# Two-branch attention layer with gated merge and feed-forward, prompt and sample

A Trainium2 kernel in raw Bass, and a series of changes to it. Each change is traced through the code, then its result is given.

The kernel runs 1024 prompt tokens and 64 sample tokens through input projections, two attention branches, a gated merge, an output projection and a feed-forward block. The sync engine loads weight chunks into the two slots of `w_raw`, the scalar and vector engines split each chunk into a high and a low part, and the tensor engine sums three products of high and low parts into `ps`. The branch `SWA` takes two trips and the branch `FOX` four; in each, the tensor engine makes scores and outputs, the vector engine takes maxima and normalises, and the scalar engine applies the exponential. What follows runs over two token groups, and the pool engine stores cache rows and the output tiles held in the two slots of `yn`. Order between engines comes from named semaphores, many with thresholds that grow with the trip number `it`, the unit, the chunk or the tile.

## The inputs

The reference program's inputs, by name, type and shape:

~~~text
x_prompt: float32 [1, 1024, 1024]
x_sample: float32 [1, 64, 1024]
cache_swa_k: float32 [1, 1, 128, 2, 64]
cache_swa_v: float32 [1, 1, 128, 2, 64]
cache_fox_k: float32 [1, 1, 2048, 8, 64]
cache_fox_v: float32 [1, 1, 2048, 8, 64]
cache_fox_logf: float32 [1, 1, 2048, 8]
g_mix: float32 [1, 1024]
w_in: float32 [1, 1024, 4360]
b_in: float32 [1, 4360]
rel_bias: float32 [32, 8]
sinks: float32 [1, 8]
w_oa: float32 [1, 512, 1024]
w_ob: float32 [1, 512, 1024]
w_out: float32 [1, 1024, 1024]
g_ffn: float32 [1, 1024]
w_gu: float32 [1, 1024, 5632]
w_down: float32 [1, 2816, 1024]
g_final: float32 [1024]
~~~

## The kernel

This version passes the check below. Parts that the changes do not touch are left out, as marked.

~~~python
from contextlib import ExitStack
import concourse.bass as bass
from concourse import mybir
F32 = mybir.dt.float32
F32R = mybir.dt.float32r
ALU = mybir.AluOpType
ACT = mybir.ActivationFunctionType
AX_X = mybir.AxisListType.X
P = 128
D = 1024
KD = D // P
SEQ, DEC, PAST = 1024, 64, 2048
T = SEQ + DEC
NPT = SEQ // P
NT = NPT + 1
HD = 64
CHUNK, WINDOW = 64, 128
FF = 2816
NFF = FF // P
EPS = 1e-6
NEG = -1e30
LOWEST = -3e38
SCALE = HD ** -0.5
N_BUCKETS, MAX_DISTANCE = 32, 128
QA, KA, VA, QB, KB, VB = 0, 4, 5, 6, 10, 14
NZ = 18
F_OFF = NZ * P
GATE_A = F_OFF + 8
GATE_B = GATE_A + D
N_IN = GATE_B + D
THIRDS = [(0, 384), (384, 768), (768, T)]
GROUPS = [(0, 4, 0, 512, [(0, 512)]), (4, 5, 512, 576, [(0, 288), (288, 576)])]
NG = 576
REL = 384
CH_B = 0
CH_G = [NZ, NZ + 98]
OFF_C, OFF_D, OFF_E, OFF_F, PER_GROUP = 0, 24, 32, 76, 98
def rows_of(t):
    return P if t < NPT else DEC
class Attention:
# ... lines 41 to 56 left out
def build_program(nc, x_prompt, x_sample, cache_swa_k, cache_swa_v, cache_fox_k, cache_fox_v, cache_fox_logf,
# ... lines 58 to 85 left out
    h_save = nc.dram_tensor("h_save", [2, P, KD, T], F32, kind="Internal").ap()
    negc_d = nc.dram_tensor("negc_d", [8, T + PAST], F32, kind="Internal").ap()
    relrow_d = nc.dram_tensor("relrow_d", [8, REL], F32, kind="Internal").ap()
    with ExitStack() as ctx:
# ... lines 90 to 125 left out
        ROW = T * 4
# ... lines 127 to 187 left out
        ps = ctx.enter_context(nc.psum_tensor("ps", [P, 8, 512], F32))
        sems = {}
        def sem(name):
            if name not in sems:
                sems[name] = ctx.enter_context(nc.semaphore(name))
            return sems[name]
# ... lines 194 to 198 left out
        N_SMALL = 11
        def v8(t, s):
            return t[:, s, :].rearrange("p (k n) -> p k n", k=8)
        def v2(t, s):
            return t[:, s, :].rearrange("p (k n) -> p k n", k=2)
        swa_units = []
        for g in range(2):
            for t in range(NT):
                for e in range(2):
                    R = rows_of(t)
# ... lines 209 to 222 left out
        for t in range(NT):
            for e in range(2):
                R = rows_of(t)
# ... lines 226 to 238 left out
        SWA, FOX = Attention(swa_units), Attention(fox_units)
# ... lines 240 to 247 left out
        N_DVE_STAGE = sum(g[0] == "dve" for g in fox_stage)
        N_ACT_STAGE = len(fox_stage) - N_DVE_STAGE
        def staged_before(n, who):
            return sum(g[0] == who for g in fox_stage[:n])
        block = ctx.enter_context(nc.Block())
        @block.sync
        def _(sp):
            def hold():
                sp.sem_inc(sem("sp_hold"), 1)
            def load_chunk(n, slot, parts):
                if not isinstance(n, int) or n >= 2:
                    sp.wait_ge(w_lo_done, n - 1)
                    hold()
                for dst, src in parts:
                    sp.dma_start(dst, src).then_inc(w_landed[slot], 16)
            def cols8(view, slot, c0):
                r = v8(w_raw, slot)
                return [(r[:, 4 * h:4 * h + 4, :], view[:, 4 * h:4 * h + 4, bass.ds(c0, P)]) for h in range(2)]
            def rows2(view, slot, k0, c0):
                r = v2(w_raw, slot)
                return [(r[:, h:h + 1, :], view[:, bass.ds(k0 + h, 1), c0:c0 + 512]) for h in range(2)]
            def cols_ab(slot, j):
                r = v8(w_raw, slot)
                return [(r[:, 0:4, :], w_oa_v[:, :, bass.ds(P * j, P)]), (r[:, 4:8, :], w_ob_v[:, :, bass.ds(P * j, P)])]
            def load_x(t):
                if t >= 2:
                    sp.wait_ge(sem("a_xn_ready"), t - 1)
                src = xp[t] if t < NPT else xs_d
                sp.dma_start(xa[0:rows_of(t), t % 2, :], src).then_inc(sem(f"xa_landed{t % 2}"), 16)
            load_x(0)
            sp.dma_start(gmix_row[:, :], g_mix.broadcast_to([P, D])).then_inc(gmix_landed, 16)
# ... lines 279 to 288 left out
            sp.dma_start(h_save[1], h_lo[:, :, :].bitcast(F32)).then_inc(sem("h_saved"), 16)
            def chunk_c(g, n, slot, kind, j):
                if kind == 0:
                    parts = cols8(w_in_v, slot, GATE_A + P * j)
                elif kind == 1:
                    parts = cols8(w_in_v, slot, GATE_B + P * j)
                else:
                    parts = cols_ab(slot, j)
                load_chunk(n, slot, parts)
            c0 = CH_G[0] + OFF_C
            chunk_c(0, c0, 0, 0, 0)
            chunk_c(0, c0 + 1, 1, 1, 0)
            def load_pair(it, first):
                if first:
                    sp.wait_ge(sem("x_negc_saved"), 16)
                    sp.wait_ge(sem("h_saved"), 32)
                    sp.wait_ge(sem("s_o_ready"), 2 * SWA.n_units)
                else:
                    sp.wait_ge(sem("x_part_done"), (it - 1) * FOX.n_parts + fox_units[2 * NPT]["part0"])
                    hold()
                sp.dma_start(negc_p[:, 0, :], negc_d[bass.ds(2 * it, 1), 0:SEQ].broadcast_to([P, SEQ])) \
                    .then_inc(sem("x_negp_landed"), 16)
                sp.dma_start(negc_p[:, 1, :], negc_d[bass.ds(2 * it + 1, 1), 0:SEQ].broadcast_to([P, SEQ])) \
                    .then_inc(sem("x_negp_landed"), 16)
                if not first:
                    sp.wait_ge(sem("x_stage_pe"), (it - 1) * len(fox_stage) + len(fox_stage))
                    hold()
                sp.dma_start(kc_raw[:, :, :], ck_fox[:, :, bass.ds(P * it, P)]).then_inc(sem("x_kc_landed"), 16)
                if not first:
                    sp.wait_ge(sem("x_part_done"), (it - 1) * FOX.n_parts + FOX.n_parts)
                    hold()
                for e in range(2):
                    sp.dma_start(negc_s[:, e, :],
                                 negc_d[bass.ds(2 * it + e, 1), SEQ:T + PAST].broadcast_to([DEC, PAST + DEC])) \
                        .then_inc(sem("x_negs_landed"), 16)
                if not first:
                    sp.wait_ge(sem("x_o_ready"), (it - 1) * FOX.n_units + FOX.n_units)
                    hold()
                sp.dma_start(vc[:, :, :], cv_fox[:, :, bass.ds(P * it, P)]).then_inc(sem("x_vc_landed"), 16)
            load_pair(0, True)
            with sp.Fori(1, 4) as it:
                load_pair(it, False)
            for g, (t0, nt, tok0, ntok, _) in enumerate(GROUPS):
                b = CH_G[g]
                if g == 0:
                    sp.wait_ge(sem("x_ot_evac"), 4 * FOX.n_tiles)
                    sp.wait_ge(sem("kv_stored"), 16 * (8 + 4 * 4))
                    sp.dma_start(gffn_row[:, :], g_ffn.broadcast_to([P, D])).then_inc(sem("grow_landed"), 16)
                    sp.dma_start(gfin_row[:, :], g_final.rearrange("(a d) -> a d", a=1).broadcast_to([P, D])) \
                        .then_inc(sem("grow_landed"), 16)
                else:
                    chunk_c(g, b, 0, 0, 0)
                    chunk_c(g, b + 1, 1, 1, 0)
                    sp.wait_ge(sem("f0_evac"), 2 * GROUPS[0][1])
                    sp.wait_ge(sem("y_ready0"), GROUPS[0][1])
                for half in range(2):
                    for k in range(2):
                        dst = (hg_hi, hg_lo)[half]
                        sp.dma_start(dst[:, 4 * k:4 * k + 4, 0:ntok].bitcast(F32),
                                     h_save[half, :, 4 * k:4 * k + 4, tok0:tok0 + ntok]).then_inc(sem(f"hg_landed{g}"), 16)
                chunk_c(g, b + 2, 0, 2, 0)
                for kind in range(3):
                    chunk_c(g, b + 3 + kind, (3 + kind) % 2, kind, 1)
                with sp.Fori(1, KD // 2) as i:
                    for q in range(6):
                        chunk_c(g, b + 6 * i + q, q % 2, q % 3, 2 * i + q // 3)
                sp.wait_ge(w_used, b + OFF_D)
                for t in range(nt):
                    src = xp[t0 + t] if t0 + t < NPT else xs_d
                    sp.dma_start(x1[0:rows_of(t0 + t), t, :], src).then_inc(sem(f"x1_landed{g}"), 16)
                for half in range(2):
                    with sp.Fori(0, 2) as i:
                        for q in range(2):
                            load_chunk(b + OFF_D + 4 * half + 2 * i + q, q, rows2(w_out_v, q, 4 * i + 2 * q, 512 * half))
# ... lines 363 to 365 left out
                for half in range(2):
                    n0 = b + OFF_F + 11 * half
                    with sp.Fori(0, 5) as i:
                        for q in range(2):
                            load_chunk(n0 + 2 * i + q, (half + q) % 2, rows2(w_down_v, (half + q) % 2, 4 * i + 2 * q, 512 * half))
                    load_chunk(n0 + 10, half, rows2(w_down_v, half, 20, 512 * half))
            sp.wait_ge(sem("kv_stored"), 16 * (8 + 4 * 4))
            for g, (_, nt, _, _, _) in enumerate(GROUPS):
                for parity in range(2):
                    sp.wait_ge(sem(f"y_stored{g}{parity}"), 16 * ((nt + 1 - parity) // 2))
        @block.gpsimd
        def _(pool):
            nc.gpsimd.memset(ident[:, :], 0.0).then_inc(sem("pool_fill"), 1)
            nc.gpsimd.memset(anti[:, :], 0.0).then_inc(sem("pool_fill"), 1)
            nc.gpsimd.memset(causal[:, :], 0.0).then_inc(sem("pool_fill"), 1)
            pool.wait_ge(sem("pool_fill"), 3)
# ... lines 382 to 390 left out
            pool.dma_start(bf_rows[:, :], b_in[:, F_OFF:GATE_A].broadcast_to([P, 8])).then_inc(small_landed, 16)
            pool.dma_start(sink_rows[:, :], sinks.broadcast_to([P, 8])).then_inc(small_landed, 16)
            pool.dma_start(wf_raw[:, :, :], w_in_v[:, :, F_OFF:GATE_A]).then_inc(small_landed, 16)
            pool.dma_start(onehot_sb[:, :], onehot).then_inc(small_landed, 16)
            pool.dma_start(relb_sb[:, :], rel_bias).then_inc(small_landed, 16)
            pool.dma_start(clf_sb[:, :, :], clf).then_inc(small_landed, 16)
            pool.dma_start(sk_swa[0:WINDOW - DEC, :], ck_swa[DEC:WINDOW, :]).then_inc(sem("kv_stored"), 16)
            pool.dma_start(sv_swa[0:WINDOW - DEC, :], cv_swa[DEC:WINDOW, :]).then_inc(sem("kv_stored"), 16)
            pool.wait_ge(sem("relrow_ready"), 1)
            pool.dma_start(relrow_d, relrow[:, :]).then_inc(sem("relrow_saved"), 16)
            pool.wait_ge(sem("relrow_saved"), 16)
            for h in range(8):
                pool.dma_start(bias_rev[:, h, :], bass.AP(relrow_d.tensor, h * REL, [[1, P], [1, 256]])) \
                    .then_inc(sem("bias_rev_landed"), 16)
            pool.wait_ge(sem("lf_ready"), 1)
            lf_v = lf[:, :].rearrange("p (t h) -> p t h", h=8)
            pool.dma_start(plf, lf_v[:, 0:NPT, :]).then_inc(sem("kv_stored"), 16)
            pool.dma_start(slf, lf_v[0:DEC, NPT, :]).then_inc(sem("kv_stored"), 16)
            pool.wait_ge(sem("negc_ready"), 2)
            pool.dma_start(negc_d, neglf[:, :]).then_inc(sem("x_negc_saved"), 16)
            pool.wait_ge(sem("x_negc_saved"), 16)
            pool.wait_ge(sem("h_saved"), 32)
            pool.wait_ge(w_used, NZ)
            pool.dma_start(ck_sb[:, :], ck_swa).then_inc(sem("swa_cache_landed"), 16)
            pool.dma_start(va_tok[:, NPT, :], cv_swa).then_inc(sem("swa_cache_landed"), 16)
            pool.wait_ge(sem("s_prep_evac"), 3)
            pool.dma_start(pk_swa, ka_out[:, 0, :]).then_inc(sem("kv_stored"), 16)
            pool.dma_start(sk_swa[WINDOW - DEC:WINDOW, :], ka_out[0:DEC, 1, :]).then_inc(sem("kv_stored"), 16)
            pool.dma_start(pv_swa, va_tok[:, NPT - 1, :]).then_inc(sem("kv_stored"), 16)
            pool.dma_start(sv_swa[WINDOW - DEC:WINDOW, :], va_tok[0:DEC, NPT + 1, :]).then_inc(sem("kv_stored"), 16)
            pool.wait_ge(sem("kv_stored"), 16 * 8)
            mask8 = causal[:, :].unsqueeze(1).broadcast_to([P, NPT, P])
            with pool.Fori(0, 4) as it:
                pool.wait_ge(sem("x_negp_landed"), 32 * it + 32)
                for e in range(2):
                    nc.gpsimd.tensor_tensor(negc_g[:, e, :].rearrange("p (t s) -> p t s", t=NPT),
                                            negc_p[:, e, :].rearrange("p (t s) -> p t s", t=NPT), mask8, ALU.add) \
                        .then_inc(sem("x_masked"), 1)
                pool.wait_ge(sem("x_negs_landed"), 32 * it + 32)
                for e in range(2):
                    nc.gpsimd.tensor_tensor(negc_s[:, e, PAST:PAST + DEC], negc_s[:, e, PAST:PAST + DEC],
                                            causal[0:DEC, 0:DEC], ALU.add).then_inc(sem("x_masked"), 1)
                pool.wait_ge(sem("x_stage_dve"), it * N_DVE_STAGE + N_DVE_STAGE)
                pool.dma_start(pk_fox[:, :, bass.ds(P * it, P)], kb_tok[:, 0:NPT, :]).then_inc(sem("kv_stored"), 16)
                pool.dma_start(sk_fox[:, bass.ds(P * it, P)], kb_tok[0:DEC, NPT, :]).then_inc(sem("kv_stored"), 16)
                pool.dma_start(pv_fox[:, :, bass.ds(P * it, P)], vb_tok[:, 0:NPT, :]).then_inc(sem("kv_stored"), 16)
                pool.dma_start(sv_fox[:, bass.ds(P * it, P)], vb_tok[0:DEC, NPT, :]).then_inc(sem("kv_stored"), 16)
            for g, (t0, nt, _, _, _) in enumerate(GROUPS):
                for t in range(nt):
                    pool.wait_ge(sem(f"y_ready{g}"), t + 1)
                    dst = yp[t0 + t] if t0 + t < NPT else ys
                    pool.dma_start(dst, yn[0:rows_of(t0 + t), t % 2, :]).then_inc(sem(f"y_stored{g}{t % 2}"), 16)
        @block.scalar
        def _(a):
            def split_hi(n, slot):
                m = (n - slot) // 2 if isinstance(n, int) else None
                a.wait_ge(w_landed[slot], 32 * (m + 1) if m is not None else 16 * (n - slot) + 32)
                if not isinstance(n, int) or n >= 2:
                    a.wait_ge(w_used, n - 1)
                nc.scalar.copy(w_hi[:, slot, :], w_raw[:, slot, :]).then_inc(w_hi_done, 1)
            def norm_square(x_ap, junk, R, tag, t):
                nc.scalar.activation(junk, x_ap, ACT.Square, accum_out=stat[0:R, t % 8, 0:1]) \
                    .then_inc(sem(f"{tag}_square"), 1)
            def norm_sqrt(R, tag, t):
                a.wait_ge(sem(f"{tag}_recip"), t + 1)
                nc.scalar.activation(stat[0:R, t % 8, 3:4], stat[0:R, t % 8, 2:3], ACT.Sqrt).then_inc(sem(f"{tag}_rstd"), 1)
            def norm_hi(dst, R, tag, t, c0):
                for q in range(2):
                    a.wait_ge(sem(f"{tag}_turned"), 2 * t + q + 1)
                    nc.scalar.copy(dst[:, 4 * q:4 * q + 4, c0:c0 + R],
                                   ps[:, 6 + q, :].rearrange("p (k c) -> p k c", k=4)[:, :, 0:R]) \
                        .then_inc(sem(f"{tag}_hi"), 1)
            def square_a(t):
                R = rows_of(t)
# ... lines 465 to 499 left out
            def attention(plan, tag, it, sink):
                U = plan.units
                def exp(u):
                    n, R, W = u["n"], u["rows"], u["width"]
                    a.wait_ge(sem(f"{tag}_m_ready"), it * plan.n_units + n + 1)
                    if sink:
                        nc.scalar.activation(sinkexp[0:R, n % 4:n % 4 + 1], u["first"], ACT.Exp,
                                             bias=negm[0:R, n % 4:n % 4 + 1])
                    nc.scalar.activation(sprob[0:R, n % 2, 0:W], sprob[0:R, n % 2, 0:W], ACT.Exp,
                                         bias=negm[0:R, n % 4:n % 4 + 1], accum_out=rowsum[0:R, n % 4:n % 4 + 1]) \
                        .then_inc(sem(f"{tag}_p_ready"), 1)
                def copy_out(u):
                    n, R, nb = u["n"], u["rows"], len(u["v"])
                    if n >= 2:
                        a.wait_ge(sem(f"{tag}_o_ready"), it * plan.n_units + n - 1)
                    for g in range(u["groups"]):
                        b0, b1 = g * u["per_bank"], min((g + 1) * u["per_bank"], nb)
                        bank = 4 + (u["group0"] + g) % 2
                        a.wait_ge(sem(f"{tag}_pt_ready"), it * plan.n_groups + u["group0"] + g + 1)
                        last_rows = u["v"][nb - 1].shape[0]
                        full = b1 if b1 < nb or last_rows == P else b1 - 1
                        if full > b0:
                            ins = nc.scalar.copy(probT[:, n % 2, b0 * R:full * R], ps[:, bank, 0:(full - b0) * R])
                        if full < b1:
                            ins = nc.scalar.copy(probT[0:last_rows, n % 2, full * R:b1 * R],
                                                 ps[0:last_rows, bank, (full - b0) * R:(b1 - b0) * R])
                        ins.then_inc(sem(f"{tag}_pt_evac"), 1)
                exp(U[0])
                for u in U:
                    if u["n"] + 1 < len(U):
                        exp(U[u["n"] + 1])
                    copy_out(u)
            a.wait_ge(sem("h_saved"), 32)
            with a.Fori(0, 2) as it:
                for g in range(2):
                    nc.scalar.mul(qa_cur[:, g, :], zT[:, bass.ds(2 * it + g, 1), :], SCALE).then_inc(sem("s_q_staged"), 1)
                attention(SWA, "s", it, True)
            with a.Fori(0, 4) as it:
                nc.scalar.mul(qb_cur[:, :], zT[:, bass.ds(QB + it, 1), :], SCALE).then_inc(sem("x_q_staged"), 1)
                k = 0
                for n, (who, (dst,), src) in enumerate(fox_stage):
                    if who == "act":
                        a.wait_ge(sem("x_stage_pe"), it * len(fox_stage) + n + 1)
                        nc.scalar.copy(dst, ps[:, 4 + n % 4, :]).then_inc(sem("x_stage_act"), 1)
                attention(FOX, "x", it, False)
            for g, (t0, nt, tok0, ntok, slices) in enumerate(GROUPS):
                b = CH_G[g]
                a.wait_ge(sem("x_ot_evac"), 4 * FOX.n_tiles)
                a.wait_ge(sem("kv_stored"), 16 * (8 + 4 * 4))
                if g == 1:
                    a.wait_ge(sem("f0_evac"), 2 * GROUPS[0][1])
                for k in range(KD):
                    blk = QA + k if k < 4 else QB + k - 4
                    nc.scalar.copy(ab_hi[:, k, 0:ntok], zT[:, blk, tok0:tok0 + ntok]).then_inc(sem(f"ab_hi{g}"), 1)
                def gate(j, which, out):
                    n = (18 if which == 0 else 26) + j
                    bcol = bin_cols[:, bass.ds(n, 1)] if not isinstance(n, int) else bin_cols[:, n:n + 1]
                    for s, (c0, c1) in enumerate(slices):
                        nc.scalar.activation(out[:, c0:c1], ps[:, 2 * (2 * which) + s, 0:c1 - c0], ACT.Sigmoid, bias=bcol) \
                            .then_inc(sem(f"gate{g}"), 1)
                def merged_hi(j):
                    a.wait_ge(sem(f"c{g}_sum"), j + 1)
                    dst = mg_hi[:, bass.ds(j, 1), 0:ntok] if not isinstance(j, int) else mg_hi[:, j, 0:ntok]
                    nc.scalar.copy(dst, tmp_b[:, 0:ntok]).then_inc(sem(f"c{g}_hi"), 1)
                def c_block(j, n, slot, first):
                    split_hi(n + 1, (slot + 1) % 2)
# ... lines 566 to 584 left out
                def square_d(t):
                    R = rows_of(t0 + t)
                    a.wait_ge(sem(f"{tag}_x1"), nt + t + 1)
                    if t >= 2:
                        a.wait_ge(sem(f"{tag}_turned"), 2 * (t - 1))
                    norm_square(x1[0:R, t, :], yn[0:R, t % 2, :], R, tag, t)
                if g == 1:
                    for parity in range(2):
                        a.wait_ge(sem(f"y_stored0{parity}"), 16 * ((GROUPS[0][1] + 1 - parity) // 2))
                square_d(0)
                for t in range(nt):
                    norm_sqrt(rows_of(t0 + t), tag, t)
                    if t + 1 < nt:
                        square_d(t + 1)
                    norm_hi(h2_hi, rows_of(t0 + t), tag, t, P * t)
                def e_block(f, n, par, first):
                    split_hi(n + 1, 1)
# ... lines 602 to 629 left out
                        act_hi(11, 0, 1, False)
                tag = f"y{g}"
                def square_y(t):
                    R = rows_of(t0 + t)
                    a.wait_ge(sem(f"f{g}_evac"), nt + t + 1)
                    if t >= 2:
                        a.wait_ge(sem(f"y_stored{g}{t % 2}"), 16 * (t // 2))
                    norm_square(x1[0:R, t, :], yn[0:R, t % 2, :], R, tag, t)
                square_y(0)
                for t in range(nt):
                    norm_sqrt(rows_of(t0 + t), tag, t)
                    if t + 1 < nt:
                        square_y(t + 1)
        @block.vector
        def _(v):
            def split_lo(n, slot):
                v.wait_ge(w_hi_done, n + 1)
                nc.vector.tensor_tensor(w_lo[:, slot, :], w_raw[:, slot, :], w_hi[:, slot, :].bitcast(F32), ALU.subtract) \
                    .then_inc(w_lo_done, 1)
            def norm_recip(R, tag, t):
# ... lines 650 to 653 left out
                nc.vector.reciprocal(s[:, 2:3], s[:, 1:2]).then_inc(sem(f"{tag}_recip"), 1)
            def norm_scale(dst, x_ap, g_row, R, tag, t):
                v.wait_ge(sem(f"{tag}_rstd"), t + 1)
                nc.vector.scalar_tensor_tensor(out=dst, in0=x_ap, scalar=stat[0:R, t % 8, 3:4], in1=g_row[0:R, :],
                                               op0=ALU.mult, op1=ALU.mult).then_inc(sem(f"{tag}_xn_ready" if tag[0] != "y" else f"y_ready{tag[1]}"), 1)
# ... lines 659 to 669 left out
            for t in range(NT):
                R = rows_of(t)
# ... lines 672 to 687 left out
            nc.vector.tensor_tensor(lg[:, 0:NPT, :], ps[:, 6, 0:NPT * 8].rearrange("p (t h) -> p t h", h=8),
                                    bf_rows[:, :].unsqueeze(1).broadcast_to([P, NPT, 8]), ALU.add).then_inc(sem("lf_step"), 1)
            nc.vector.tensor_tensor(lg[0:DEC, NPT, :], ps[0:DEC, 6, NPT * 8:NT * 8], bf_rows[0:DEC, :], ALU.add) \
                .then_inc(sem("lf_step"), 1)
# ... lines 692 to 721 left out
            v.wait_ge(sem("scan"), 2)
            nc.vector.tensor_copy(rinv[0:8, 0:1], neglf[:, SEQ + PAST + DEC - 1:]).then_inc(sem("negc_ready"), 1)
            v.wait_ge(sem("negc_ready"), 1)
            nc.vector.tensor_scalar(neglf[:, SEQ:], neglf[:, SEQ:], rinv[0:8, 0:1], None, ALU.subtract) \
# ... lines 726 to 730 left out
            v.wait_ge(sem("bias_evac"), 4)
            nc.vector.memset(bias[0:CHUNK, :, WINDOW + CHUNK:256], NEG).then_inc(sem("bias_evac"), 1)
            nc.vector.memset(bias[CHUNK:P, :, 0:CHUNK], NEG).then_inc(sem("bias_evac"), 1)
            with v.Fori(1, NZ // 2) as i:
# ... lines 735 to 740 left out
            for kv in range(2):
                for half in range(2):
                    src = zT[64 * kv:64 * kv + 64, KA, :]
                    nc.vector.tensor_copy(ka_dup[64 * half:64 * half + 64, kv, 0:SEQ], src[:, 0:SEQ]).then_inc(sem("dup"), 1)
                    nc.vector.tensor_copy(ka_dup[64 * half:64 * half + 64, kv, SEQ + WINDOW:], src[:, SEQ:T]).then_inc(sem("dup"), 1)
            for q in range(2):
                v.wait_ge(sem("s_prep_pe"), q + 1)
# ... lines 748 to 751 left out
            nc.vector.tensor_copy(ka_out[0:DEC, 1, :], ps[0:DEC, 6, P:2 * P])
            nc.vector.tensor_copy(ka_out[:, 0, :], ps[:, 6, 2 * P:3 * P]).then_inc(sem("s_prep_evac"), 1)
            v.wait_ge(sem("s_prep_pe"), 4)
            for kv in range(2):
# ... lines 756 to 762 left out
            def attention(plan, tag, it, sink, dst_block):
                U = plan.units
                self_n = [0]
                n_self = plan.n_units * (2 if sink else 1)
                def chained(ins):
                    self_n[0] += 1
                    ins.then_inc(sem(f"{tag}_self"), 1)
                    v.wait_ge(sem(f"{tag}_self"), it * n_self + self_n[0])
                def scores(u):
                    n, R = u["n"], u["rows"]
                    col = 0
                    k = 0
                    for c, piece in enumerate(u["pieces"]):
                        if n >= 2 and c == 0:
                            v.wait_ge(sem(f"{tag}_pt_ready"), it * plan.n_groups + U[n - 2]["group1"])
                        pc = u["piece0"] + c
                        v.wait_ge(sem(f"{tag}_s_ready"), it * plan.n_pieces + pc + 1)
                        v.sem_inc(sem("v_hold"), 1)
                        src = ps[0:R, 2 * (pc % 2):2 * (pc % 2) + 2, :].rearrange("p b c -> p (b c)")
                        for off, w, add in piece["parts"]:
                            nc.vector.tensor_tensor_reduce(
                                out=sprob[0:R, n % 2, col + off:col + off + w], in0=src[:, off:off + w], in1=add,
                                scale=1.0, scalar=u["first"], op0=ALU.add, op1=ALU.max,
                                accum_out=maxpart[0:R, n % 4, k:k + 1]).then_inc(sem(f"{tag}_part_done"), 1)
                            k += 1
                        col += piece["w"]
                    v.wait_ge(sem(f"{tag}_part_done"), it * plan.n_parts + u["part1"])
                    nc.vector.tensor_reduce(negm[0:R, n % 4:n % 4 + 1], maxpart[0:R, n % 4, 0:k], AX_X, ALU.max, negate=True) \
                        .then_inc(sem(f"{tag}_m_ready"), 1)
                def normalise(u):
                    n, R, e = u["n"], u["rows"], u["e"]
                    c = slice(n % 4, n % 4 + 1)
                    v.wait_ge(sem(f"{tag}_o_ready"), it * plan.n_units + n + 1)
                    if sink:
                        chained(nc.vector.tensor_tensor(rowsum[0:R, c], rowsum[0:R, c], sinkexp[0:R, c], ALU.add))
                    chained(nc.vector.reciprocal(rinv[0:R, c], rowsum[0:R, c]))
                    nc.vector.tensor_scalar(o_tok[0:R, (n // 2) % 2, 64 * e:64 * e + 64], ps[0:R, 6, 0:HD], rinv[0:R, c], None,
                                            ALU.mult).then_inc(sem(f"{tag}_o_evac"), 1)
                def turn_back(u):
                    R, tl = u["rows"], u["n"] // 2
                    v.wait_ge(sem(f"{tag}_ot_ready"), it * plan.n_tiles + tl + 1)
                    nc.vector.tensor_copy(zT[:, bass.ds(dst_block(it, u["g"]), 1), P * u["t"]:P * u["t"] + R], ps[:, 7, 0:R]) \
                        .then_inc(sem(f"{tag}_ot_evac"), 1)
                scores(U[0])
                scores(U[1])
                for n in range(len(U)):
                    if n + 2 < len(U):
                        scores(U[n + 2])
                    if n >= 1:
                        normalise(U[n - 1])
                    if n >= 2 and (n - 2) % 2 == 1:
                        turn_back(U[n - 2])
                normalise(U[-1])
                turn_back(U[-1])
            with v.Fori(0, 2) as it:
                nc.vector.tensor_copy(ka_cur[:, :], ka_dup[:, bass.ds(it, 1), :]).then_inc(sem("s_staged"), 1)
                nc.vector.tensor_copy(va_cur[:, 0:NT, :], va_tok[:, 0:NT, bass.ds(HD * it, HD)]).then_inc(sem("s_staged"), 1)
                nc.vector.tensor_copy(va_cur[0:DEC, NT, :], va_tok[0:DEC, NT, bass.ds(HD * it, HD)]).then_inc(sem("s_staged"), 1)
                nc.vector.tensor_copy(bias_cur[:, :, :], bias[:, bass.ds(4 * it, 4), :]).then_inc(sem("s_staged"), 1)
                nc.vector.tensor_copy(sink_cur[:, :], sink_rows[:, bass.ds(4 * it, 4)]).then_inc(sem("s_staged"), 1)
                v.wait_ge(sem("s_staged"), 5 * it + 5)
                v.wait_ge(small_landed, 16 * 8)
                attention(SWA, "s", it, True, lambda i, g: 2 * i + g)
            v.wait_ge(sem("kv_stored"), 16 * 8)
            with v.Fori(0, 4) as it:
                nc.vector.tensor_copy(vb_cur[:, :], zT[:, bass.ds(VB + it, 1), :]).then_inc(sem("x_staged"), 1)
                nc.vector.tensor_copy(kb_cur[:, :], zT[:, bass.ds(KB + it, 1), :]).then_inc(sem("x_staged"), 1)
                v.wait_ge(sem("kv_stored"), 16 * 8 + 64 * it)
                for n, (who, (dst,), src) in enumerate(fox_stage):
                    if who == "dve":
                        R = dst.shape[0]
                        v.wait_ge(sem("x_stage_pe"), it * len(fox_stage) + n + 1)
                        nc.vector.tensor_copy(dst, ps[0:R, 4 + n % 4, 0:len(src) * P].rearrange("p (t c) -> p t c", t=len(src))) \
                            .then_inc(sem("x_stage_dve"), 1)
                v.wait_ge(sem("x_masked"), 4 * it + 4)
                attention(FOX, "x", it, False, lambda i, g: QB + i)
            for g, (t0, nt, tok0, ntok, slices) in enumerate(GROUPS):
# ... lines 840 to 846 left out
                def times_gate(out, sig, which):
                    for s, (c0, c1) in enumerate(slices):
                        nc.vector.tensor_tensor(out[:, c0:c1], ps[:, 2 * (2 * which + 1) + s, 0:c1 - c0], sig[:, c0:c1], ALU.mult) \
                            .then_inc(sem(f"c{g}_gated"), 1)
# ... lines 851 to 875 left out
                def residual(half, done, name):
                    v.wait_ge(w_used, done)
                    for t in range(nt):
                        R = rows_of(t0 + t)
                        part = x1[0:R, t, 512 * half:512 * half + 512]
                        nc.vector.tensor_tensor(part, ps[0:R, (half * nt + t) % 6, :], part, ALU.add).then_inc(sem(name), 1)
                for q in range(3):
                    split_lo(b + OFF_D + q + 1, (q + 1) % 2)
                split_lo(b + OFF_D + 4, 0)
                split_lo(b + OFF_D + 5, 1)
                v.wait_ge(sem(f"x1_landed{g}"), 16 * nt)
                residual(0, b + OFF_D + 4, f"d{g}_x1")
                for q in range(5, 8):
# ... lines 889 to 893 left out
                for t in range(nt):
                    R = rows_of(t0 + t)
# ... lines 896 to 920 left out
                def act_lo(m, kt, par):
                    v.wait_ge(sem(f"f{g}_ahi"), m + 1)
                    nc.vector.tensor_tensor(as_lo[:, par, :, 0:ntok], act[:, bass.ds(kt, 2), 0:ntok],
                                            as_hi[:, par, :, 0:ntok].bitcast(F32), ALU.subtract).then_inc(sem(f"f{g}_alo"), 1)
# ... lines 925 to 939 left out
                for t in range(nt):
                    R = rows_of(t0 + t)
# ... lines 942 to 945 left out
        def _(pe):
            def split_product(out, l_hi, l_lo, r_hi, r_lo, start, stop):
                nc.tensor.matmul(out, l_hi, r_hi, start=start, stop=False)
                nc.tensor.matmul(out, l_hi, r_lo, start=False, stop=False)
                return nc.tensor.matmul(out, l_lo, r_hi, start=False, stop=stop)
# ... lines 951 to 977 left out
            for t in range(NT):
                R = rows_of(t)
# ... lines 980 to 996 left out
            for n, tiles in enumerate(groups):
                if n >= 2:
                    pe.wait_ge(sem("turn_lf_dve"), n - 1)
                for j, src in enumerate(tiles):
                    R = src.shape[0]
# ... lines 1002 to 1025 left out
            def attention(plan, tag, it):
                U = plan.units
                parts_before = []
                for u in U:
                    k = u["part0"]
                    for p in u["pieces"]:
                        k += len(p["parts"])
                        parts_before.append(k)
                def hold():
                    pe.sem_inc(sem("pe_hold"), 1)
                def scores(u):
                    for c, piece in enumerate(u["pieces"]):
                        pc = u["piece0"] + c
                        if pc >= 2:
                            pe.wait_ge(sem(f"{tag}_part_done"), it * plan.n_parts + parts_before[pc - 2])
                            hold()
                        for c0 in range(0, piece["w"], 512):
                            w = min(512, piece["w"] - c0)
                            last = nc.tensor.matmul(ps[0:u["rows"], 2 * (pc % 2) + c0 // 512, 0:w], u["q"],
                                                    piece["keys"][:, c0:c0 + w], start=True, stop=True)
                        last.then_inc(sem(f"{tag}_s_ready"), 1)
                def turn(u):
                    n, R, nb = u["n"], u["rows"], len(u["v"])
                    pe.wait_ge(sem(f"{tag}_p_ready"), it * plan.n_units + n + 1)
                    for g in range(u["groups"]):
                        gi = u["group0"] + g
                        if gi >= 2:
                            pe.wait_ge(sem(f"{tag}_pt_evac"), it * plan.n_groups + gi - 1)
                        hold()
                        for j, blk in enumerate(range(g * u["per_bank"], min((g + 1) * u["per_bank"], nb))):
                            K = u["v"][blk].shape[0]
                            last = nc.tensor.transpose(ps[0:K, 4 + gi % 2, j * R:j * R + R],
                                                       sprob[0:R, n % 2, P * blk:P * blk + K], ident[0:R, 0:R])
                        last.then_inc(sem(f"{tag}_pt_ready"), 1)
                def outputs(u):
                    n, R, nb = u["n"], u["rows"], len(u["v"])
                    pe.wait_ge(sem(f"{tag}_pt_evac"), it * plan.n_groups + u["group1"])
                    if n >= 1:
                        pe.wait_ge(sem(f"{tag}_o_evac"), it * plan.n_units + n)
                    if tag == "x" and u["t"] == NPT and u["e"] == 0:
                        pe.wait_ge(sem("x_vc_landed"), 16 * it + 16)
                    hold()
                    for blk, val in enumerate(u["v"]):
                        K = val.shape[0]
                        last = nc.tensor.matmul(ps[0:R, 6, 0:HD], probT[0:K, n % 2, blk * R:blk * R + R], val,
                                                start=blk == 0, stop=blk == nb - 1)
                    last.then_inc(sem(f"{tag}_o_ready"), 1)
                def turn_outputs(u):
                    R, tl = u["rows"], u["n"] // 2
                    pe.wait_ge(sem(f"{tag}_o_evac"), it * plan.n_units + u["n"] + 1)
                    if tl >= 1:
                        pe.wait_ge(sem(f"{tag}_ot_evac"), it * plan.n_tiles + tl)
                    hold()
                    nc.tensor.transpose(ps[:, 7, 0:R], o_tok[0:R, tl % 2, :], ident[0:R, 0:R]).then_inc(sem(f"{tag}_ot_ready"), 1)
                scores(U[0])
                scores(U[1])
                for n in range(len(U)):
                    turn(U[n])
                    if n + 2 < len(U):
                        scores(U[n + 2])
                    if n >= 2 and (n - 2) % 2 == 1:
                        turn_outputs(U[n - 2])
                    if n >= 1:
                        outputs(U[n - 1])
                outputs(U[-1])
                turn_outputs(U[-1])
            with pe.Fori(0, 2) as it:
                pe.wait_ge(sem("s_staged"), 5 * it + 5)
                pe.wait_ge(sem("s_q_staged"), 2 * it + 2)
                attention(SWA, "s", it)
            with pe.Fori(0, 4) as it:
                pe.wait_ge(sem("x_staged"), 2 * it + 2)
                pe.wait_ge(sem("x_kc_landed"), 16 * it + 16)
                for n, (who, _, srcs) in enumerate(fox_stage):
                    if n >= 4:
                        prev = fox_stage[n - 4][0]
                        total = N_DVE_STAGE if prev == "dve" else N_ACT_STAGE
                        pe.wait_ge(sem(f"x_stage_{prev}"), it * total + staged_before(n - 3, prev))
                    pe.sem_inc(sem("pe_hold"), 1)
                    for j, src in enumerate(srcs):
                        last = nc.tensor.transpose(ps[0:src.shape[1], 4 + n % 4, P * j:P * j + P], src, ident[:, :])
                    last.then_inc(sem("x_stage_pe"), 1)
                pe.wait_ge(sem("x_q_staged"), it + 1)
                pe.wait_ge(sem("x_stage_dve"), it * N_DVE_STAGE + N_DVE_STAGE)
                pe.wait_ge(sem("x_stage_act"), it * N_ACT_STAGE + N_ACT_STAGE)
                attention(FOX, "x", it)
            pe.wait_ge(sem("x_ot_evac"), 4 * FOX.n_tiles)
            for g, (t0, nt, tok0, ntok, slices) in enumerate(GROUPS):
                b = CH_G[g]
                ns = len(slices)
                if g == 1:
                    pe.wait_ge(sem("f0_evac"), 2 * GROUPS[0][1])
                pe.wait_ge(sem(f"hg_landed{g}"), 64)
                def c_block(j, n, slot, first):
# ... lines 1120 to 1140 left out
                def token_products(slot, half, first, last_k, l_hi, l_lo, k_of):
                    hi, lo = v2(w_hi, slot), v2(w_lo, slot)
                    for q in range(2):
                        for t in range(nt):
                            R = rows_of(t0 + t)
# ... lines 1146 to 1151 left out
                for half in range(2):
                    for c in range(4):
                        n = b + OFF_D + 4 * half + c
                        pe.wait_ge(w_lo_done, n + 1)
                        if half == 1 and c == 0 and 2 * nt > 6:
                            pe.wait_ge(sem(f"d{g}_x1"), 2 * nt - 6)
                        token_products(c % 2, half, c == 0, c == 3, lambda k: mg_hi[:, k, :], lambda k: mg_lo[:, k, :], 2 * c) \
                            .then_inc(w_used, 1)
                for t in range(nt):
                    turn_tile(yn[0:rows_of(t0 + t), t % 2, :], rows_of(t0 + t), t, f"d{g}")
                pe.wait_ge(sem(f"d{g}_lo"), 2 * nt)
                def e_block(f, n, par, first):
                    pe.wait_ge(w_lo_done, n + 1)
# ... lines 1165 to 1175 left out
                for half in range(2):
# ... lines 1177 to 1182 left out
                    if half == 1 and 2 * nt > 6:
                        pe.wait_ge(sem(f"f{g}_evac"), 2 * nt - 6)
                    f_chunk(n0, 11 * half, half, True, False)
                    with pe.Fori(0, 4) as i:
# ... lines 1187 to 1190 left out
_INS = ['x_prompt', 'x_sample', 'cache_swa_k', 'cache_swa_v', 'cache_fox_k', 'cache_fox_v', 'cache_fox_logf',
        'g_mix', 'w_in', 'b_in', 'rel_bias', 'sinks', 'w_oa', 'w_ob', 'w_out', 'g_ffn', 'w_gu', 'w_down', 'g_final']
_OUTS = [(1, 1024, 1024), (1, 64, 1024), (1, 1, 128, 2, 64), (1, 1, 128, 2, 64), (1, 1, 1024, 8, 64), (1, 1, 1024, 8, 64),
# ... lines 1194 to 1201 left out
def kernel(**inputs):
# ... lines 1203 to 1208 left out
    for name in _INS:
        a = _np.ascontiguousarray(inputs[name])
        arrays[f"in_{name}_dram"] = a
        args.append(nc.dram_tensor(f"in_{name}_dram", a.shape, _mybir.dt.from_np(a.dtype), kind="ExternalInput").ap())
    arrays["in_onehot_dram"] = bucket_onehot()
    args.append(nc.dram_tensor("in_onehot_dram", (N_BUCKETS, REL), _mybir.dt.float32, kind="ExternalInput").ap())
    for i, shape in enumerate(_OUTS):
        args.append(nc.dram_tensor(f"out_{i}_dram", shape, _mybir.dt.float32, kind="ExternalOutput").ap())
# ... lines 1217 to 1220 left out
~~~

## The check

Each version is built for the chip and then run in the instruction-level simulator with its race detector on. The run must end, and the outputs must be finite and agree with the reference within bounds. A version can fail by a data race (a PSUM bank conflict among them), a semaphore race, a deadlock, NaN or inf, wrong values, a read of memory that it has not written, or a refusal by the build. The simulator fills memory that was never written with NaN and refuses most reads of bytes that still belong to an earlier tile.

## Change 1, to the kernel above

This one passes the check and is taken as given; some later changes start from it.

~~~diff
--- before.py
+++ after.py
@@ -332,7 +332,6 @@
                 b = CH_G[g]
                 if g == 0:
                     sp.wait_ge(sem("x_ot_evac"), 4 * FOX.n_tiles)
-                    sp.wait_ge(sem("kv_stored"), 16 * (8 + 4 * 4))
                     sp.dma_start(gffn_row[:, :], g_ffn.broadcast_to([P, D])).then_inc(sem("grow_landed"), 16)
                     sp.dma_start(gfin_row[:, :], g_final.rearrange("(a d) -> a d", a=1).broadcast_to([P, D])) \
                         .then_inc(sem("grow_landed"), 16)
@@ -369,7 +368,8 @@
                         for q in range(2):
                             load_chunk(n0 + 2 * i + q, (half + q) % 2, rows2(w_down_v, (half + q) % 2, 4 * i + 2 * q, 512 * half))
                     load_chunk(n0 + 10, half, rows2(w_down_v, half, 20, 512 * half))
-            sp.wait_ge(sem("kv_stored"), 16 * (8 + 4 * 4))
+            sp.wait_ge(sem("small_stored"), 16 * 8)
+            sp.wait_ge(sem("x_tok_stored"), 16 * 4 * 4)
             for g, (_, nt, _, _, _) in enumerate(GROUPS):
                 for parity in range(2):
                     sp.wait_ge(sem(f"y_stored{g}{parity}"), 16 * ((nt + 1 - parity) // 2))
@@ -394,8 +394,8 @@
             pool.dma_start(onehot_sb[:, :], onehot).then_inc(small_landed, 16)
             pool.dma_start(relb_sb[:, :], rel_bias).then_inc(small_landed, 16)
             pool.dma_start(clf_sb[:, :, :], clf).then_inc(small_landed, 16)
-            pool.dma_start(sk_swa[0:WINDOW - DEC, :], ck_swa[DEC:WINDOW, :]).then_inc(sem("kv_stored"), 16)
-            pool.dma_start(sv_swa[0:WINDOW - DEC, :], cv_swa[DEC:WINDOW, :]).then_inc(sem("kv_stored"), 16)
+            pool.dma_start(sk_swa[0:WINDOW - DEC, :], ck_swa[DEC:WINDOW, :]).then_inc(sem("small_stored"), 16)
+            pool.dma_start(sv_swa[0:WINDOW - DEC, :], cv_swa[DEC:WINDOW, :]).then_inc(sem("small_stored"), 16)
             pool.wait_ge(sem("relrow_ready"), 1)
             pool.dma_start(relrow_d, relrow[:, :]).then_inc(sem("relrow_saved"), 16)
             pool.wait_ge(sem("relrow_saved"), 16)
@@ -404,8 +404,8 @@
                     .then_inc(sem("bias_rev_landed"), 16)
             pool.wait_ge(sem("lf_ready"), 1)
             lf_v = lf[:, :].rearrange("p (t h) -> p t h", h=8)
-            pool.dma_start(plf, lf_v[:, 0:NPT, :]).then_inc(sem("kv_stored"), 16)
-            pool.dma_start(slf, lf_v[0:DEC, NPT, :]).then_inc(sem("kv_stored"), 16)
+            pool.dma_start(plf, lf_v[:, 0:NPT, :]).then_inc(sem("small_stored"), 16)
+            pool.dma_start(slf, lf_v[0:DEC, NPT, :]).then_inc(sem("small_stored"), 16)
             pool.wait_ge(sem("negc_ready"), 2)
             pool.dma_start(negc_d, neglf[:, :]).then_inc(sem("x_negc_saved"), 16)
             pool.wait_ge(sem("x_negc_saved"), 16)
@@ -414,11 +414,11 @@
             pool.dma_start(ck_sb[:, :], ck_swa).then_inc(sem("swa_cache_landed"), 16)
             pool.dma_start(va_tok[:, NPT, :], cv_swa).then_inc(sem("swa_cache_landed"), 16)
             pool.wait_ge(sem("s_prep_evac"), 3)
-            pool.dma_start(pk_swa, ka_out[:, 0, :]).then_inc(sem("kv_stored"), 16)
-            pool.dma_start(sk_swa[WINDOW - DEC:WINDOW, :], ka_out[0:DEC, 1, :]).then_inc(sem("kv_stored"), 16)
-            pool.dma_start(pv_swa, va_tok[:, NPT - 1, :]).then_inc(sem("kv_stored"), 16)
-            pool.dma_start(sv_swa[WINDOW - DEC:WINDOW, :], va_tok[0:DEC, NPT + 1, :]).then_inc(sem("kv_stored"), 16)
-            pool.wait_ge(sem("kv_stored"), 16 * 8)
+            pool.dma_start(pk_swa, ka_out[:, 0, :]).then_inc(sem("small_stored"), 16)
+            pool.dma_start(sk_swa[WINDOW - DEC:WINDOW, :], ka_out[0:DEC, 1, :]).then_inc(sem("small_stored"), 16)
+            pool.dma_start(pv_swa, va_tok[:, NPT - 1, :]).then_inc(sem("small_stored"), 16)
+            pool.dma_start(sv_swa[WINDOW - DEC:WINDOW, :], va_tok[0:DEC, NPT + 1, :]).then_inc(sem("small_stored"), 16)
+            pool.wait_ge(sem("small_stored"), 16 * 8)
             mask8 = causal[:, :].unsqueeze(1).broadcast_to([P, NPT, P])
             with pool.Fori(0, 4) as it:
                 pool.wait_ge(sem("x_negp_landed"), 32 * it + 32)
@@ -431,10 +431,10 @@
                     nc.gpsimd.tensor_tensor(negc_s[:, e, PAST:PAST + DEC], negc_s[:, e, PAST:PAST + DEC],
                                             causal[0:DEC, 0:DEC], ALU.add).then_inc(sem("x_masked"), 1)
                 pool.wait_ge(sem("x_stage_dve"), it * N_DVE_STAGE + N_DVE_STAGE)
-                pool.dma_start(pk_fox[:, :, bass.ds(P * it, P)], kb_tok[:, 0:NPT, :]).then_inc(sem("kv_stored"), 16)
-                pool.dma_start(sk_fox[:, bass.ds(P * it, P)], kb_tok[0:DEC, NPT, :]).then_inc(sem("kv_stored"), 16)
-                pool.dma_start(pv_fox[:, :, bass.ds(P * it, P)], vb_tok[:, 0:NPT, :]).then_inc(sem("kv_stored"), 16)
-                pool.dma_start(sv_fox[:, bass.ds(P * it, P)], vb_tok[0:DEC, NPT, :]).then_inc(sem("kv_stored"), 16)
+                pool.dma_start(pk_fox[:, :, bass.ds(P * it, P)], kb_tok[:, 0:NPT, :]).then_inc(sem("x_tok_stored"), 16)
+                pool.dma_start(sk_fox[:, bass.ds(P * it, P)], kb_tok[0:DEC, NPT, :]).then_inc(sem("x_tok_stored"), 16)
+                pool.dma_start(pv_fox[:, :, bass.ds(P * it, P)], vb_tok[:, 0:NPT, :]).then_inc(sem("x_tok_stored"), 16)
+                pool.dma_start(sv_fox[:, bass.ds(P * it, P)], vb_tok[0:DEC, NPT, :]).then_inc(sem("x_tok_stored"), 16)
             for g, (t0, nt, _, _, _) in enumerate(GROUPS):
                 for t in range(nt):
                     pool.wait_ge(sem(f"y_ready{g}"), t + 1)
@@ -545,7 +545,7 @@
             for g, (t0, nt, tok0, ntok, slices) in enumerate(GROUPS):
                 b = CH_G[g]
                 a.wait_ge(sem("x_ot_evac"), 4 * FOX.n_tiles)
-                a.wait_ge(sem("kv_stored"), 16 * (8 + 4 * 4))
+                a.wait_ge(sem("x_tok_stored"), 16 * 4 * 4)
                 if g == 1:
                     a.wait_ge(sem("f0_evac"), 2 * GROUPS[0][1])
                 for k in range(KD):
@@ -823,11 +823,11 @@
                 v.wait_ge(sem("s_staged"), 5 * it + 5)
                 v.wait_ge(small_landed, 16 * 8)
                 attention(SWA, "s", it, True, lambda i, g: 2 * i + g)
-            v.wait_ge(sem("kv_stored"), 16 * 8)
+            v.wait_ge(sem("small_stored"), 16 * 8)
             with v.Fori(0, 4) as it:
                 nc.vector.tensor_copy(vb_cur[:, :], zT[:, bass.ds(VB + it, 1), :]).then_inc(sem("x_staged"), 1)
                 nc.vector.tensor_copy(kb_cur[:, :], zT[:, bass.ds(KB + it, 1), :]).then_inc(sem("x_staged"), 1)
-                v.wait_ge(sem("kv_stored"), 16 * 8 + 64 * it)
+                v.wait_ge(sem("x_tok_stored"), 64 * it)
                 for n, (who, (dst,), src) in enumerate(fox_stage):
                     if who == "dve":
                         R = dst.shape[0]
~~~

## Change 2, on top of change 1

~~~diff
--- before.py
+++ after.py
@@ -332,6 +332,7 @@
                 b = CH_G[g]
                 if g == 0:
                     sp.wait_ge(sem("x_ot_evac"), 4 * FOX.n_tiles)
+                    sp.wait_ge(sem("x_tok_stored"), 16 * 4 * 4)
                     sp.dma_start(gffn_row[:, :], g_ffn.broadcast_to([P, D])).then_inc(sem("grow_landed"), 16)
                     sp.dma_start(gfin_row[:, :], g_final.rearrange("(a d) -> a d", a=1).broadcast_to([P, D])) \
                         .then_inc(sem("grow_landed"), 16)
@@ -1051,7 +1052,6 @@
                         gi = u["group0"] + g
                         if gi >= 2:
                             pe.wait_ge(sem(f"{tag}_pt_evac"), it * plan.n_groups + gi - 1)
-                        hold()
                         for j, blk in enumerate(range(g * u["per_bank"], min((g + 1) * u["per_bank"], nb))):
                             K = u["v"][blk].shape[0]
                             last = nc.tensor.transpose(ps[0:K, 4 + gi % 2, j * R:j * R + R],
@@ -1064,7 +1064,6 @@
                         pe.wait_ge(sem(f"{tag}_o_evac"), it * plan.n_units + n)
                     if tag == "x" and u["t"] == NPT and u["e"] == 0:
                         pe.wait_ge(sem("x_vc_landed"), 16 * it + 16)
-                    hold()
                     for blk, val in enumerate(u["v"]):
                         K = val.shape[0]
                         last = nc.tensor.matmul(ps[0:R, 6, 0:HD], probT[0:K, n % 2, blk * R:blk * R + R], val,
@@ -1075,7 +1074,6 @@
                     pe.wait_ge(sem(f"{tag}_o_evac"), it * plan.n_units + u["n"] + 1)
                     if tl >= 1:
                         pe.wait_ge(sem(f"{tag}_ot_evac"), it * plan.n_tiles + tl)
-                    hold()
                     nc.tensor.transpose(ps[:, 7, 0:R], o_tok[0:R, tl % 2, :], ident[0:R, 0:R]).then_inc(sem(f"{tag}_ot_ready"), 1)
                 scores(U[0])
                 scores(U[1])
@@ -1090,7 +1088,7 @@
                 outputs(U[-1])
                 turn_outputs(U[-1])
             with pe.Fori(0, 2) as it:
-                pe.wait_ge(sem("s_staged"), 5 * it + 5)
+                pe.wait_ge(sem("s_staged"), 4 * it + 4)
                 pe.wait_ge(sem("s_q_staged"), 2 * it + 2)
                 attention(SWA, "s", it)
             with pe.Fori(0, 4) as it:
@@ -1101,7 +1099,6 @@
                         prev = fox_stage[n - 4][0]
                         total = N_DVE_STAGE if prev == "dve" else N_ACT_STAGE
                         pe.wait_ge(sem(f"x_stage_{prev}"), it * total + staged_before(n - 3, prev))
-                    pe.sem_inc(sem("pe_hold"), 1)
                     for j, src in enumerate(srcs):
                         last = nc.tensor.transpose(ps[0:src.shape[1], 4 + n % 4, P * j:P * j + P], src, ident[:, :])
                     last.then_inc(sem("x_stage_pe"), 1)
~~~

The change adds an `x_tok_stored` wait before the `gffn_row` load, removes the `pe_hold` increments from `turn`, `outputs`, `turn_outputs` and the staging loop, and lowers the tensor engine's `s_staged` threshold. Two things are to be checked: whether `4 * it + 4` on `s_staged` covers `ka_cur` and `va_cur` in both iterations, and whether each wait still holds back the matmuls and transposes behind it without `pe_hold`.

In each SWA trip the vector engine posts `s_staged` five times, in the order `ka_cur`, `va_cur[:, 0:NT, :]`, `va_cur[0:DEC, NT, :]`, `bias_cur`, `sink_cur`. Its queue is strict FIFO, as the Trainium skill's page "PSUM — Partial Sum Buffer" states. In trip 0 the threshold is 4, which the `bias_cur` copy posts. Trip 0 ends at 5. In trip 1 the threshold is 8, that is 5 plus 3, which the second `va_cur` copy posts. The bias and sink enter on the vector engine through `in1=add` and `u["first"]`, behind its own `s_staged` wait at `5 * it + 5`, and the scalar engine's `exp` reads `u["first"]` behind `s_m_ready`, which the vector engine posts after that wait, so both trips are covered.

Every printed use of `pe_hold` is an increment. The same page says that semaphore operations run on the sequencer and wait only for dispatch, so the removed lines never held the array back. Each `pe.wait_ge` still stands ahead of its transposes and matmuls in the tensor engine's own stream.

The added sync wait asks 16 * 4 * 4 = 256, and the pool's four stores in four trips post 16 * 16 = 256.

Verdict: it passes the check.

Result: the version passed the check.

## Change 3, on top of change 1

~~~diff
--- before.py
+++ after.py
@@ -332,6 +332,7 @@
                 b = CH_G[g]
                 if g == 0:
                     sp.wait_ge(sem("x_ot_evac"), 4 * FOX.n_tiles)
+                    sp.wait_ge(sem("x_tok_stored"), 16 * 4 * 4)
                     sp.dma_start(gffn_row[:, :], g_ffn.broadcast_to([P, D])).then_inc(sem("grow_landed"), 16)
                     sp.dma_start(gfin_row[:, :], g_final.rearrange("(a d) -> a d", a=1).broadcast_to([P, D])) \
                         .then_inc(sem("grow_landed"), 16)
@@ -368,7 +369,7 @@
                         for q in range(2):
                             load_chunk(n0 + 2 * i + q, (half + q) % 2, rows2(w_down_v, (half + q) % 2, 4 * i + 2 * q, 512 * half))
                     load_chunk(n0 + 10, half, rows2(w_down_v, half, 20, 512 * half))
-            sp.wait_ge(sem("small_stored"), 16 * 8)
+            sp.wait_ge(sem("small_stored"), 16 * 10)
             sp.wait_ge(sem("x_tok_stored"), 16 * 4 * 4)
             for g, (_, nt, _, _, _) in enumerate(GROUPS):
                 for parity in range(2):
@@ -588,9 +589,6 @@
                     if t >= 2:
                         a.wait_ge(sem(f"{tag}_turned"), 2 * (t - 1))
                     norm_square(x1[0:R, t, :], yn[0:R, t % 2, :], R, tag, t)
-                if g == 1:
-                    for parity in range(2):
-                        a.wait_ge(sem(f"y_stored0{parity}"), 16 * ((GROUPS[0][1] + 1 - parity) // 2))
                 square_d(0)
                 for t in range(nt):
                     norm_sqrt(rows_of(t0 + t), tag, t)
~~~

The change adds an `x_tok_stored` wait before the `gffn_row` load, raises the final `small_stored` threshold to `16 * 10`, and removes the scalar engine's `y_stored0` waits ahead of `square_d` in the second group. Two things are to be checked: whether the first group's stores have finished reading `yn` before `square_d` writes it, and whether the increments of `small_stored` add up to its final threshold.

`yn` has two slots, chosen by `t % 2`. Group 0 has 4 tiles, so the pool's stores of tiles 0 and 2 read slot 0 and bring `y_stored00` to 16 and then 32. In group 0 the scalar engine's `square_y` asks 16 of `y_stored00` at t = 2 and 16 of `y_stored01` at t = 3. The deleted lines asked 32 of each. Group 1's `square_d(0)` now waits for `d1_x1` at 5 + 0 + 1 = 6 and writes `yn[0:R, t % 2, :]`, slot 0. The sync engine's wait for `y_ready0` at 4 tells that the tiles were scaled, not that they were stored. Of slot 0's stores the scalar engine has therefore waited only for tile 0's when it overwrites the slot that tile 2's store may still be reading.

`small_stored` gets 2 + 2 + 4 = 8 increments of 16, which is 128, so the final wait for `16 * 10` = 160 never ends. That is a second fault. It stands after all the sync engine's loads and holds back nothing that `square_d(0)` needs, so the overwrite of `yn` comes first.

Verdict: it fails with a data race.

Result: the version failed with a data race.

~~~text
RaceCondition: Single-core race (core 0)
WRITE(yn_130) without proper synchronization with prior op READ(yn_130) that updates y_stored00 to 32, but this WRITE only waited on y_stored00 >= 16. The prior op is SDMA packets on SWDGE queue 0 (qPoolDynamic) engines 0,1,2,3,4,5,6,7,8,9,10,11,12,13,14,15 (#46 on engine 0).
Prior Instruction I-1091 :  PL DMACopy wait:S[y_ready0]>=3 out=[dt.float32@out_0_dram_set+262144:[[1024, 128], [1, 1024]]] in=[dt.float32@yn_130_set:[[2048, 128], [1, 1024]]] queue=qPoolDynamic mode=Copy oob_is_err=True cce_op=AluOpType.bypass single_packet=False ant_dge_precooked=False  update:S[y_stored00]+=16
[cut]
~~~

## Change 4, on top of change 1

This one passes the check and is taken as given; later changes start from it.

~~~diff
--- before.py
+++ after.py
@@ -332,6 +332,7 @@
                 b = CH_G[g]
                 if g == 0:
                     sp.wait_ge(sem("x_ot_evac"), 4 * FOX.n_tiles)
+                    sp.wait_ge(sem("x_tok_stored"), 16 * 4 * 4)
                     sp.dma_start(gffn_row[:, :], g_ffn.broadcast_to([P, D])).then_inc(sem("grow_landed"), 16)
                     sp.dma_start(gfin_row[:, :], g_final.rearrange("(a d) -> a d", a=1).broadcast_to([P, D])) \
                         .then_inc(sem("grow_landed"), 16)
@@ -545,7 +546,6 @@
             for g, (t0, nt, tok0, ntok, slices) in enumerate(GROUPS):
                 b = CH_G[g]
                 a.wait_ge(sem("x_ot_evac"), 4 * FOX.n_tiles)
-                a.wait_ge(sem("x_tok_stored"), 16 * 4 * 4)
                 if g == 1:
                     a.wait_ge(sem("f0_evac"), 2 * GROUPS[0][1])
                 for k in range(KD):
~~~

## Change 5, on top of change 4

~~~diff
--- before.py
+++ after.py
@@ -346,10 +346,14 @@
                         dst = (hg_hi, hg_lo)[half]
                         sp.dma_start(dst[:, 4 * k:4 * k + 4, 0:ntok].bitcast(F32),
                                      h_save[half, :, 4 * k:4 * k + 4, tok0:tok0 + ntok]).then_inc(sem(f"hg_landed{g}"), 16)
-                chunk_c(g, b + 2, 0, 2, 0)
-                for kind in range(3):
-                    chunk_c(g, b + 3 + kind, (3 + kind) % 2, kind, 1)
-                with sp.Fori(1, KD // 2) as i:
+                if g == 0:
+                    chunk_c(g, b + 2, 0, 2, 0)
+                    for kind in range(3):
+                        chunk_c(g, b + 3 + kind, (3 + kind) % 2, kind, 1)
+                    lo = 1
+                else:
+                    lo = 0
+                with sp.Fori(lo, KD // 2) as i:
                     for q in range(6):
                         chunk_c(g, b + 6 * i + q, q % 2, q % 3, 2 * i + q // 3)
                 sp.wait_ge(w_used, b + OFF_D)
@@ -369,11 +373,10 @@
                         for q in range(2):
                             load_chunk(n0 + 2 * i + q, (half + q) % 2, rows2(w_down_v, (half + q) % 2, 4 * i + 2 * q, 512 * half))
                     load_chunk(n0 + 10, half, rows2(w_down_v, half, 20, 512 * half))
-            sp.wait_ge(sem("small_stored"), 16 * 8)
+            sp.wait_ge(sem("small_stored"), 16 * 10)
             sp.wait_ge(sem("x_tok_stored"), 16 * 4 * 4)
-            for g, (_, nt, _, _, _) in enumerate(GROUPS):
-                for parity in range(2):
-                    sp.wait_ge(sem(f"y_stored{g}{parity}"), 16 * ((nt + 1 - parity) // 2))
+            sp.wait_ge(sem("y_stored0"), 16 * GROUPS[0][1])
+            sp.wait_ge(sem("y_stored1"), 16 * GROUPS[1][1])
         @block.gpsimd
         def _(pool):
             nc.gpsimd.memset(ident[:, :], 0.0).then_inc(sem("pool_fill"), 1)
@@ -440,7 +443,7 @@
                 for t in range(nt):
                     pool.wait_ge(sem(f"y_ready{g}"), t + 1)
                     dst = yp[t0 + t] if t0 + t < NPT else ys
-                    pool.dma_start(dst, yn[0:rows_of(t0 + t), t % 2, :]).then_inc(sem(f"y_stored{g}{t % 2}"), 16)
+                    pool.dma_start(dst, yn[0:rows_of(t0 + t), t % 2, :]).then_inc(sem(f"y_stored{g}"), 16)
         @block.scalar
         def _(a):
             def split_hi(n, slot):
@@ -546,6 +549,7 @@
             for g, (t0, nt, tok0, ntok, slices) in enumerate(GROUPS):
                 b = CH_G[g]
                 a.wait_ge(sem("x_ot_evac"), 4 * FOX.n_tiles)
+                a.wait_ge(sem("x_tok_stored"), 16 * 4 * 4)
                 if g == 1:
                     a.wait_ge(sem("f0_evac"), 2 * GROUPS[0][1])
                 for k in range(KD):
@@ -588,9 +592,6 @@
                     if t >= 2:
                         a.wait_ge(sem(f"{tag}_turned"), 2 * (t - 1))
                     norm_square(x1[0:R, t, :], yn[0:R, t % 2, :], R, tag, t)
-                if g == 1:
-                    for parity in range(2):
-                        a.wait_ge(sem(f"y_stored0{parity}"), 16 * ((GROUPS[0][1] + 1 - parity) // 2))
                 square_d(0)
                 for t in range(nt):
                     norm_sqrt(rows_of(t0 + t), tag, t)
@@ -633,7 +634,7 @@
                     R = rows_of(t0 + t)
                     a.wait_ge(sem(f"f{g}_evac"), nt + t + 1)
                     if t >= 2:
-                        a.wait_ge(sem(f"y_stored{g}{t % 2}"), 16 * (t // 2))
+                        a.wait_ge(sem(f"y_stored{g}"), 16 * (t - 1))
                     norm_square(x1[0:R, t, :], yn[0:R, t % 2, :], R, tag, t)
                 square_y(0)
                 for t in range(nt):
~~~

The change restructures the second group's `chunk_c` loop, merges the `y_stored` parities per group, raises the final `small_stored` threshold, drops a `yn` wait before `square_d` and restores the scalar `x_tok_stored` wait. Two things are to be checked: whether each second-group chunk enters `w_raw` exactly once, as `w_landed` is counted, and whether each `small_stored` and `y_stored` threshold is reached, and only after the stores it stands for.

In group 1, `b` is NZ + 98 = 116, and the earlier `else` branch already calls `chunk_c(g, b, 0, 0, 0)` and `chunk_c(g, b + 1, 1, 1, 0)`. With `lo = 0` the loop loads both chunks again at i = 0, and each slot of `w_landed` gains 32 too many. This fault lies behind the sync engine's wait for `y_ready0` at 4, which needs `norm_sqrt` of tile 3. On the scalar engine that follows group 0's `square_y(2)`, which is met first.

There `y_stored0` now counts the stores of both `yn` slots. `norm_sqrt` of tile 1 precedes `square_y(2)`, so `y_ready0` can reach 2 and the pool can issue tile 1's store while tile 0's is in flight. `square_y(2)` waits for 16 * (2 - 1) = 16 and overwrites slot 0, which tile 0's store reads. The Trainium skill's page "DMA: Bandwidth & Descriptors" says that a store's 16 engines finish independently, so either store can supply the counts.

`small_stored` at 160 against 8 * 16 = 128, and the dropped wait before `square_d`, lie later.

Verdict: it fails with a semaphore race.

Result: the version failed with a semaphore race.

~~~text
SemaphoreRace: Activation (I-2250) waits for semaphore $133 y_stored0 >= 16, which can be met by Pool (I-1069) (incremented it to 16) and also by Pool (I-1071) (incremented it to 32): on hardware the wait may pass after either.
~~~
